# A change to a kernel

A Trainium2 kernel in Tile for eight cores. Each change is traced through the code before it is run; then its result is given, and at the end why.

## The inputs

From the reference program:

~~~python
D_MODEL = 2048
BATCH = 1
SEQ = 256
DEPTH = 1
N_HEADS = 16
N_KV_HEADS = 4
HEAD_DIM = D_MODEL // N_HEADS
GROUP = N_HEADS // N_KV_HEADS
Q_BLOCK = 128
ROPE_THETA = 10000.0
AXIS_DIM = HEAD_DIM // 2
GRID_W = 64
CONV_WIDTH = D_MODEL // 2
CONV_KERNEL = 31
D_FF = 4 * D_MODEL
PLE_DIM = 256
N_BRANCHES = 2
EPS = 1e-6
Q_W = N_HEADS * HEAD_DIM
KV_W = N_KV_HEADS * HEAD_DIM
IN_W = 2 * CONV_WIDTH + Q_W + 2 * KV_W + N_BRANCHES * D_MODEL
kernel_name = "hybrid_conformer_gqa_axial_gated_encoder_block"
_drawn_inputs = setup_float32
def setup_float32(seed: int = 0) -> dict:
    key = jax.random.key(0)
    ks = jax.random.split(key, 24)
    f32 = jnp.float32
    def nrm(k, shape, scale):
        return jax.random.normal(k, shape, f32) * scale
    def gain(k, shape):
        return 1.0 + 0.02 * jax.random.normal(k, shape, f32)
    return {
        "x": nrm(ks[0], (BATCH, SEQ, D_MODEL), 1.0),
        "p": nrm(ks[1], (DEPTH, BATCH, SEQ, PLE_DIM), 1.0),
        "norm_mix": gain(ks[2], (DEPTH, D_MODEL)),
        "w_in": nrm(ks[3], (DEPTH, D_MODEL, IN_W), D_MODEL ** -0.5),
        "w_dw": nrm(ks[4], (DEPTH, CONV_KERNEL, CONV_WIDTH), CONV_KERNEL ** -0.5),
        "conv_ln_g": gain(ks[5], (DEPTH, CONV_WIDTH)),
        "conv_ln_b": nrm(ks[6], (DEPTH, CONV_WIDTH), 0.02),
        "w_conv_proj": nrm(ks[7], (DEPTH, CONV_WIDTH, D_MODEL), CONV_WIDTH ** -0.5),
        "q_norm": gain(ks[8], (DEPTH, HEAD_DIM)),
        "k_norm": gain(ks[9], (DEPTH, HEAD_DIM)),
        "w_attn_proj": nrm(ks[10], (DEPTH, Q_W, D_MODEL), Q_W ** -0.5),
        "w_out": nrm(ks[11], (DEPTH, D_MODEL, D_MODEL), D_MODEL ** -0.5),
        "norm_ffn": gain(ks[12], (DEPTH, D_MODEL)),
        "w_ff1": nrm(ks[13], (DEPTH, D_MODEL, D_FF), D_MODEL ** -0.5),
        "w_ff2": nrm(ks[14], (DEPTH, D_FF, D_MODEL), D_FF ** -0.5),
        "norm_ple": gain(ks[15], (DEPTH, D_MODEL)),
        "w_ple_gate": nrm(ks[16], (DEPTH, D_MODEL, D_MODEL), D_MODEL ** -0.5),
        "w_ple_proj": nrm(ks[17], (DEPTH, PLE_DIM, D_MODEL), PLE_DIM ** -0.5),
        "norm_final": gain(ks[18], (D_MODEL,)),
    }
def setup_float32(seed=0):
    import zlib
    import numpy as np
    out = dict(_drawn_inputs(seed))
    spreads = {}
    factors = {'norm_mix': 7.076,
     'conv_ln_g': 28.752,
     'conv_ln_b': 29.118,
     'q_norm': 8.0,
     'k_norm': 8.0,
     'norm_ffn': 9.369,
     'norm_ple': 200.0,
     'norm_final': 22.427,
     'p': 8.0,
     'w_ple_gate': 8.0,
     'w_ple_proj': 8.0}
    for name, (base, spread) in spreads.items():
        noise = np.random.default_rng([zlib.crc32(name.encode()), seed]).standard_normal(out[name].shape)
        drawn = base * np.exp(spread * noise) if base else spread * noise
        out[name] = __import__('jax').numpy.asarray(drawn.astype(out[name].dtype))
    for name, factor in factors.items():
        out[name] = (out[name] * factor).astype(out[name].dtype)
    return out
def setup_inputs():
    return {k: jnp.asarray(v).astype(jnp.bfloat16) for k, v in setup_float32(0).items()}
~~~

## The kernel

This version passes the check below. Parts that the changes do not touch are left out, as marked.

~~~python
import contextlib
import numpy as np
import concourse.bass as bass
from concourse import mybir
P = 128
S = 256
D = 2048
KT = D // P
NT = 31
EPS = 1e-6
BF = mybir.dt.bfloat16
F16 = mybir.dt.float16
F32 = mybir.dt.float32
FR = mybir.dt.float32r
ALU = mybir.AluOpType
AF = mybir.ActivationFunctionType
AX = mybir.AxisListType.X
ENG = mybir.EngineType
GROUPS = [list(range(8))]
G3S = 2.0 ** -8
KO = list(range(0, KT, 2)) + list(range(1, KT, 2))
def input_shard_spec():
# ... lines 23 to 38 left out
def _rope_tables():
    pos = np.arange(S)
    inv = 10000.0 ** (-np.arange(0, 64, 2, dtype=np.float64) / 64)
    row = (pos // 64)[:, None] * inv[None, :]
    col = (pos % 64)[:, None] * inv[None, :]
    cos = np.concatenate([np.cos(row), np.cos(row), np.cos(col), np.cos(col)], 1)
    sin = np.concatenate([-np.sin(row), np.sin(row), -np.sin(col), np.sin(col)], 1)
    t = np.stack([cos, sin], 1).astype(np.float16)
    return t.reshape(2, P, 2, P).transpose(1, 2, 0, 3).reshape(P, 512).copy()
def kernel(tc, ins, outs):
    nc = tc.nc
    out = outs[0]
    pid = nc.sync.partition_id()
    pid_v = nc.vector.partition_id()
# ... lines 53 to 59 left out
    ):
        early = es.enter_context(tc.sbuf_pool(name="early", bufs=1))
        cur = [sb]
        def T(shape, dt, name, tag=None):
            return cur[0].tile(shape, dt, name=name, tag=tag or name)
        def E(shape, dt, name, tag=None):
            return early.tile(shape, dt, name=name, tag=tag or name)
        def bank(name):
            return pz.tile([P, 512], F32, name=name, tag="z")
        def tbank(name, dt=F32):
            return pt.tile([P, 512 if dt == F32 else 1024], dt, name=name, tag="t")
        paced = []
        def wload(dst, src, lag=4, after=None):
            i = nc.sync.dma_start(out=dst, in_=src)
            if len(paced) >= lag:
                tc.add_manual_dep(i.ins, paced[-lag].ins.name, sync_dep, reason="pace")
            if after is not None:
                tc.add_manual_dep(i.ins, after.ins.name, sync_dep, reason="behind an exchange")
            paced.append(i)
        pending = []
        def issue(n, after=None, lag=4):
            for _ in range(min(n, len(pending))):
                dst, src = pending.pop(0)
                wload(dst, src, lag, after)
                after = None
        mm = nc.tensor.matmul
        V = nc.vector
        A = nc.scalar
        G = nc.gpsimd
        x_sb = [E([P, D], BF, f"x{b}") for b in range(2)]
        wqkv = E([P, KT, 384], BF, "wqkv")
        rt = E([P, 2, 2, 2, P], F32, "rt")
        wcab = E([P, KT, 256], BF, "wcab")
        diag = E([P, NT, P], BF, "diag")
        cst_mine = T([P, 4], F32, "cst_mine")
        cst_all = T([P, 8, 4], F32, "cst_all")
        def two(shape, dt, name):
            return [T(shape, dt, f"{name}_{b}") for b in range(2)]
        kv_mine = E([P, 2, P], F16, "kv_mine")
        kv_all = E([P, 8, 2, P], F16, "kv_all")
        y_mine, y_all = two([P, P], F16, "y_mine"), two([P, 8, P], F16, "y_all")
        o_mine, o_all = two([P, 2, P], F16, "o_mine"), two([P, 8, 2, P], F16, "o_all")
        def four(shape, dt, name):
            return [two(shape, dt, f"{name}{b}") for b in range(2)]
        m_mine, m_all = four([P, P], F16, "m_mine"), four([P, 8, P], F16, "m_all")
        h2_mine, h2_all = four([P, P], F16, "h2_mine"), four([P, 8, P], F16, "h2_all")
        s2_mine, s2_all = two([P, 1], F32, "s2_mine"), two([P, 8, 1], F32, "s2_all")
        rs_all = [two([P, 8, P], F16, f"rs_all{b}") for b in range(2)]
        h3_mine = [two([P, P], F16, f"h3_mine{b}") for b in range(2)]
        h3_all = [two([P, 8, P], F16, f"h3_all{b}") for b in range(2)]
        s3_mine, s3_all = two([P, 2], F32, "s3_mine"), two([P, 8, 2], F32, "s3_all")
        x3_mine, x3_all = two([P, 256], BF, "x3_mine"), two([P, 8, 256], BF, "x3_all")
        s4_mine, s4_all = two([P, 1], F32, "s4_mine"), two([P, 8, 1], F32, "s4_all")
        shared = [cst_all, kv_all, *y_all, *o_all, *sum(m_all, []), *sum(h2_all, []), *s2_all, *rs_all[0], *rs_all[1], *h3_all[0], *h3_all[1], *s3_all, *x3_all, *s4_all]
        rowg = E([16, P], BF, "rowg")
        roww = E([NT, P], BF, "roww")
        rows = E([6, P], BF, "rows")
        tab = E([P, 2, 2, P], F16, "tab")
        gq = E([P, 2, P], BF, "gq")
        gfin = T([P, 256], BF, "gfin")
        xo_sb = E([P, 2, 256], BF, "xo_sb")
        wg = E([P, KT, 512], BF, "wg")
        idf = T([P, P], F32, "idf")
        idb = T([P, P], BF, "idb")
        idh = T([P, P], F16, "idh")
        w_in = ins["w_in"][0].rearrange("(k p) n -> p k n", p=P)
        def win(dst, col, n, k0, k1):
            wload(dst, w_in[:, k0:k1, bass.ds(col, n)])
        def load(name, kt, n, step, order=None):
            src = ins[name][0].rearrange("(k p) n -> p k n", p=P)
            n1 = min(n, 1024)
            tiles = [T([P, step, n], BF, f"{name}_{i}") for i in range(kt // step)]
            for i in order or range(kt // step):
                for c in range(0, n, n1):
                    pending.append((tiles[i][:, :, c:c + n1], src[:, i * step:(i + 1) * step, c:c + n1]))
            return lambda k: tiles[k // step][:, k % step, :]
        def loads():
            nc.sync.dma_start(out=rowg[:], in_=ins["norm_mix"][0].rearrange("(k p) -> k p", p=P))
            for c in range(2):
                for b, q in ((0, A), (1, nc.sync)):
                    q.dma_start(out=x_sb[b][:, c * 1024:c * 1024 + 1024], in_=ins["x"][0, b * P:(b + 1) * P, c * 1024:c * 1024 + 1024])
            G.memset(idf[:], 0.0)
            G.affine_select(out=idf[:], in_=idf[:], compare_op=ALU.not_equal, fill=1.0, base=0,
# ... lines 143 to 153 left out
            for c in range(2):
                win(wqkv[:, c * 8:c * 8 + 8, 256:384], pid * 128 + 4096, 128, c * 8, c * 8 + 8)
            nc.sync.dma_start(out=tab[:].rearrange("p a b c -> p (a b c)"), in_=tab_d[:, :])
            nc.sync.dma_start(out=gq[:, 0, :], in_=ins["q_norm"][0].partition_broadcast(P))
            nc.sync.dma_start(out=gq[:, 1, :], in_=ins["k_norm"][0].partition_broadcast(P))
            for w in range(2):
                for c in range(4):
                    pending.append((wg[:, c * 4:c * 4 + 4, w * 256:w * 256 + 256], w_in[:, c * 4:c * 4 + 4, bass.ds(pid * 256 + 5120 + 2048 * w, 256)]))
            wcp = load("w_conv_proj", 8, 256, 4)
            return load("w_attn_proj", KT, 256, 4), wcp, load("w_out", KT, 256, 4)
        ones = T([P, P], F32, "ones")
        onesr = T([P, P], FR, "onesr")
        mhalf = T([P, 4], F32, "mhalf")
        def rsq(ap, n):
            G.tensor_tensor(out=ap, in0=ap, in1=mhalf[:, 0:n], op=ALU.pow)
        with (
            tc.manual_schedule(engines={ENG.PE, ENG.SP, ENG.Pool, ENG.Activation, ENG.DVE}),
            tc.collective(replica_groups=GROUPS, shared_outs=[t[:] for t in shared], sems=30) as cc,
        ):
            sems = list(cc.sems)
            statj = T([P, 16], F32, "statj")
            def mean_eps(dst, src, n, scale, eps):
                V.tensor_scalar(out=statj[:, 0:n], in0=src, scalar1=scale, scalar2=eps, op0=ALU.mult, op1=ALU.add, accum_out=dst)
            def gather(dst, src, pat="R p n t -> S p R n t", **kw):
                s = sems.pop(0)
                kw = kw or dict(repeat=pat)
                inc = cc.remote_dma_broadcast_einops(dst[:], src[:], remote_sem=s, **kw)
                cc.wait_inc(s, inc, acquire=[dst[:]])
            wap, wcp, wout = loads()
            issue(3)
            wz = E([P, S], BF, "wz")
            V.memset(wz[:], 0.0)
            zw = bank("ps_warm")
            def warm(n):
                for _ in range(n):
                    mm(zw[:, 0:S], lhsT=wz[:, 0:P], rhs=wz[:], start=True, stop=True)
            warm(8)
            V.memset(ones[:], 1.0)
            V.memset(mhalf[:], -0.5)
            V.tensor_copy(onesr[:], ones[:])
            act0 = E([P, 1], F32, "act0")
            A.activation(out=act0[:], in_=ones[:, 0:1], func=AF.Tanh)
            pid_j = E([P, 1], F32, "pid_j")
            V.tensor_copy(pid_j[:], ones[:, bass.ds(pid_v, 1)])
            V.tensor_copy(idb[:], idf[:])
            V.tensor_copy(idh[:], idf[:])
            u_pad = E([P, S + NT - 1], F16, "u_pad")
            V.memset(u_pad[:], 0.0)
            cols = T([P, 64], F32, "cols")
            ps = tbank("ps_cols", BF)
            nc.tensor.transpose(ps[:, 0:16], rowg[:], idb[0:16, 0:16])
            V.tensor_copy(cols[:, 0:16], ps[:, 0:16])
# ... lines 206 to 208 left out
            def x_group(b, q, on_act):
                ps = pz.tile([P, 1024], BF, name="ps_x", tag="z")
                for j in range(4):
                    k = q * 4 + j
                    nc.tensor.transpose(ps[:, j * P:(j + 1) * P], x_sb[b][:, k * P:(k + 1) * P], idb[:])
                if not on_act:
                    V.tensor_tensor(
# ... lines 216 to 218 left out
                        op=ALU.mult)
                else:
                    for j in range(4):
                        k = q * 4 + j
                        A.activation(out=hT[:, k, b * P:(b + 1) * P], in_=ps[:, j * P:(j + 1) * P], func=AF.Copy, scale=g_mix[:, k:k + 1])
            for q, b, on_act in ((0, 0, 0), (1, 0, 1), (0, 1, 0), (1, 1, 1), (2, 0, 0), (3, 0, 1), (2, 1, 0), (3, 1, 0)):
                x_group(b, q, on_act)
            ps = tbank("ps_cols2", BF)
            nc.tensor.transpose(ps[:, 0:NT], roww[:], idb[0:NT, 0:NT])
            wdw = T([P, NT], F32, "wdw")
            V.tensor_scalar(out=wdw[:], in0=ps[:, 0:NT], scalar1=0.5, scalar2=None, op0=ALU.mult)
            rx = T([P, 2], F32, "rx")
            rx2 = T([P, 2], F32, "rx2")
            junkx = E([P, D], BF, "junkx")
            for b in range(2):
                A.activation(out=junkx[:], in_=x_sb[b][:], func=AF.Square, accum_out=rx[:, b:b + 1])
            def diags(t0, t1):
                for t in range(t0, t1):
                    V.tensor_scalar(out=diag[:, t, :], in0=idb[:], scalar1=wdw[:, t:t + 1], scalar2=None, op0=ALU.mult)
            diags(0, 22)
            V.tensor_scalar(out=rx[:], in0=rx[:], scalar1=1.0 / D, scalar2=EPS, op0=ALU.mult, op1=ALU.add)
            rsq(rx[:], 2)
            diags(22, NT)
            V.tensor_tensor(out=rx2[:], in0=rx[:], in1=rx[:], op=ALU.mult)
            V.tensor_scalar(out=rx2[:], in0=rx2[:], scalar1=1.0 / P, scalar2=None, op0=ALU.mult)
            dg = E([P, 4, P], FR, "dg")
            for b in range(2):
                V.tensor_scalar(out=dg[:, b, :], in0=idf[:], scalar1=rx[:, b:b + 1], scalar2=None, op0=ALU.mult)
            gsw = E([P, 2, P], F32, "gsw")
            g4 = gq[:].rearrange("p h (a t j) -> p (h a) t j", a=2, t=2)
            gs4 = gsw[:].rearrange("p h (a t j) -> p (h a) t j", a=2, t=2)
            def rope_table(eng, w):
                for t in range(2):
                    eng.tensor_copy(gs4[:, w * 2:w * 2 + 2, t, :], g4[:, w * 2:w * 2 + 2, 1 - t, :])
                eng.tensor_tensor(out=rt[:, w, 0, :, :], in0=tab[:, 0, :, :], in1=gq[:, w, :].unsqueeze(1).to_broadcast([P, 2, P]), op=ALU.mult)
                eng.tensor_tensor(out=rt[:, w, 1, :, :], in0=tab[:, 1, :, :], in1=gsw[:, w, :].unsqueeze(1).to_broadcast([P, 2, P]), op=ALU.mult)
            zq = bank("ps_q")
            for c in range(4):
                for b in range(2):
                    for k in range(c * 4, c * 4 + 4):
                        mm(zq[:, b * 256:b * 256 + 256], lhsT=hT[:, k, b * P:(b + 1) * P], rhs=wqkv[:, k, 0:256], start=(k == 0 and b == 0), stop=(k == KT - 1 and b == 1))
            psc = [bank("ps_c") for n in range(2)]
            def cab(n, k0=0, k1=KT):
                for k in range(k0, k1):
                    mm(psc[n][:, 0:S], lhsT=wcab[:, k, n * P:(n + 1) * P], rhs=hT[:, k, :], start=(k == 0), stop=(k == KT - 1))
            cab(1)
            cab(0, 0, 8)
            prx = tbank("ps_rx")
            mm(prx[:, 0:S], lhsT=onesr[:], rhs=dg[:, 0:2, :].rearrange("p a t -> p (a t)"), start=True, stop=True)
            cab(0, 8, KT)
            ps3 = tbank("ps_cols3", BF)
            nc.tensor.transpose(ps3[:, 0:6], rows[:], idb[0:6, 0:6])
            R = E([P, S], F32, "R")
            vt = E([P, 2, P], F16, "vt")
            qT = E([P, 2, S], F16, "qT")
            kT = E([P, S], F16, "kT")
            junk = E([P, P], BF, "junk")
            t1 = E([P, 2, 2, P], F32, "t1")
            t2 = E([P, 2, 2, P], F32, "t2")
            def swapped(b, dst, z, w, nh):
                r = rt[:, w, 1, b, :].rearrange("p (a t j) -> p a t j", a=2, t=2)
                zz = z.rearrange("p h (a t j) -> p h a t j", a=2, t=2)
                dd = dst.rearrange("p h (a t j) -> p h a t j", a=2, t=2)
                for u in range(2):
                    if nh == 1:
                        V.tensor_tensor(out=dd[:, 0, :, u, :], in0=zz[:, 0, :, 1 - u, :], in1=r[:, :, u, :], op=ALU.mult)
                    else:
                        V.tensor_tensor(out=dd[:, :, :, u, :], in0=zz[:, :, :, 1 - u, :], in1=r[:, :, u, :].unsqueeze(1).to_broadcast([P, 2, 2, 32]), op=ALU.mult)
            zq3 = zq[:].rearrange("p (b h d) -> p b h d", b=2, h=2)
# ... lines 288 to 291 left out
            for b in range(2):
                for h in range(2):
                    A.activation(out=junk[:], in_=zq3[:, b, h, :], func=AF.Square, accum_out=sq[:, b, h:h + 1])
            A.copy(R[:], prx[:, 0:S])
            V.tensor_tensor(out=sq[:], in0=sq[:], in1=rx2[:].unsqueeze(2).to_broadcast([P, 2, 2]), op=ALU.mult)
            V.tensor_scalar(out=sq[:], in0=sq[:], scalar1=EPS, scalar2=None, op0=ALU.add)
            rsq(sq[:].rearrange("p b h -> p (b h)"), 4)
            zk = bank("ps_k")
            for c in range(2):
                for b in range(2):
                    for k in range(c * 8, c * 8 + 8):
                        mm(zk[:, b * P:(b + 1) * P], lhsT=hT[:, k, b * P:(b + 1) * P], rhs=wqkv[:, k, 256:384], start=(k == 0 and b == 0), stop=(k == KT - 1 and b == 1))
            V.tensor_tensor(out=tb[:], in0=psc[1][:, 0:S], in1=R[:], op=ALU.mult)
            A.activation(out=tb[:], in_=tb[:], func=AF.Tanh, scale=0.5)
            V.tensor_tensor(out=ta[:], in0=psc[0][:, 0:S], in1=R[:], op=ALU.mult)
            V.scalar_tensor_tensor(out=u_pad[:, 15:15 + S], in0=tb[:], scalar=1.0, in1=ta[:], op0=ALU.add, op1=ALU.mult)
            for b in range(2):
                ikv = A.activation(out=kv_mine[:, b, :], in_=zk[:, b * P:(b + 1) * P], func=AF.Copy, scale=rx[:, b:b + 1])
            gather(kv_all, kv_mine)
            issue(100, after=ikv)
            pcv = bank("ps_conv")
            for t in range(NT):
                mm(pcv[:, 0:S], lhsT=diag[:, t, :], rhs=u_pad[:, t:t + S], start=(t == 0), stop=(t == NT - 1))
            V.tensor_tensor(out=sq[:], in0=sq[:], in1=rx[:].unsqueeze(2).to_broadcast([P, 2, 2]), op=ALU.mult)
            for b in range(2):
                V.tensor_copy(xo_sb[:, b, :], x_sb[b][:, bass.ds(pid_v * 256, 256)])
            V.tensor_copy(cols[:, 47:53], ps3[:, 0:6])
            g_ple = T([P, 2], F32, "g_ple")
            g_ple256 = T([P, 2], F32, "g_ple256")
            g_ffn = cols[:, 49:51]
            g_ffnh = T([P, 2], F32, "g_ffnh")
            lnh = T([P, 2], F32, "lnh")
            for o, a, f in ((g_ple, cols[:, 51:53], G3S), (g_ple256, cols[:, 51:53], G3S * 256), (g_ffnh, g_ffn, 0.5), (lnh, cols[:, 47:49], 0.5)):
                V.tensor_scalar(out=o[:], in0=a, scalar1=f, scalar2=None, op0=ALU.mult)
            rope_table(V, 0)
            rope_table(G, 1)
            V.tensor_tensor(out=t1[:], in0=zq3, in1=rt[:, 0, 0, :, :].unsqueeze(2).to_broadcast([P, 2, 2, P]), op=ALU.mult)
            for b in range(2):
                swapped(b, t2[:, b, :, :], zq3[:, b, :, :], 0, 2)
            V.tensor_tensor(out=t1[:], in0=t1[:], in1=t2[:], op=ALU.add)
            for b in range(2):
                for h in range(2):
                    A.activation(out=qn[:, b, h, :], in_=t1[:, b, h, :], func=AF.Copy, scale=sq[:, b, h:h + 1])
            kx = E([P, 2, P], F16, "kx")
            sk = E([P, 2], F32, "sk")
            kn = E([P, 2, P], F16, "kn")
            kt1 = E([P, 2, P], F32, "kt1")
            kt2 = E([P, 2, P], F32, "kt2")
            jv = pid_v // 2
            V.tensor_copy(kx[:], kv_all[:, bass.ds(jv, 1), :, :].rearrange("p o b d -> p (o b) d"))
            for b in range(2):
                V.scalar_tensor_tensor(out=junk[:], in0=kx[:, b, :], scalar=1.0, in1=kx[:, b, :], op0=ALU.mult, op1=ALU.mult, accum_out=sk[:, b:b + 1])
            V.tensor_scalar(out=sk[:], in0=sk[:], scalar1=1.0 / P, scalar2=EPS, op0=ALU.mult, op1=ALU.add)
            rsq(sk[:], 2)
            V.tensor_copy(vt[:], kv_all[:, bass.ds(jv + 4, 1), :, :].rearrange("p o b d -> p (o b) d"))
            cu = E([P, 2, S], FR, "cu")
            A.copy(cu[:, 0, :], pcv[:, 0:S])
            A.activation(out=cu[:, 1, :], in_=pcv[:, 0:S], func=AF.Square)
            V.tensor_tensor(out=kt1[:], in0=kx[:], in1=rt[:, 1, 0, :, :], op=ALU.mult)
            for b in range(2):
                swapped(b, kt2[:, b:b + 1, :], kx[:, b:b + 1, :], 1, 1)
            tg = T([P, 2, 2, S], F16, "tg")
            gt = E([P, 2, S], F32, "gt")
            psg = [bank("ps_g")]
            def gate_mm(ps, w, n, k0=0, k1=KT):
                for k in range(k0, k1):
                    mm(ps[:, n * S:(n + 1) * S], lhsT=wg[:, k, w * 256 + n * P:w * 256 + (n + 1) * P], rhs=hT[:, k, :], start=(k == 0), stop=(k == KT - 1))
            def gate_ew(ps, w):
                V.tensor_tensor(out=gt[:], in0=ps[:].rearrange("p (n t) -> p n t", n=2), in1=R[:].unsqueeze(1).to_broadcast([P, 2, S]), op=ALU.mult)
                A.activation(out=tg[:, w, :, :], in_=gt[:], func=AF.Tanh, scale=0.5)
            gate_mm(psg[0], 0, 0, 0, 5)
            pst = tbank("ps_cst")
            for b in range(2):
                for w in range(2):
                    c = (b * 2 + w) * 2
                    mm(pst[:, c:c + 2], lhsT=cu[:, w, b * P:(b + 1) * P], rhs=onesr[:, 0:2], start=True, stop=True)
            V.tensor_tensor(out=kt1[:], in0=kt1[:], in1=kt2[:], op=ALU.add)
            for b in range(2):
                V.tensor_scalar(out=kn[:, b, :], in0=kt1[:, b, :], scalar1=sk[:, b:b + 1], scalar2=None, op0=ALU.mult)
            V.tensor_copy(cst_mine[:], pst[:, 0:8].rearrange("p (c o) -> p c o", o=2)[:, :, 0])
            gather(cst_all, cst_mine, "R p f -> S p R f")
            gate_mm(psg[0], 0, 0, 5, 10)
            ps = tbank("ps_qT", F16)
# ... lines 375 to 383 left out
            st = E([P, 4], F32, "st")
            V.tensor_reduce(out=st[:], in_=cst_all[:].rearrange("p r f -> p f r"), axis=AX, op=ALU.add)
            V.tensor_scalar(out=st[:], in0=st[:], scalar1=1.0 / 1024, scalar2=None, op0=ALU.mult)
            st3 = st[:].rearrange("p (b w) -> p b w", w=2)
# ... lines 388 to 404 left out
            def softmax(b):
                V.tensor_reduce(out=mx[:, b, :], in_=pss[b][:].rearrange("p (h s) -> p h s", h=2), axis=AX, op=ALU.max)
                V.tensor_scalar(out=mx[:, b, :], in0=mx[:, b, :], scalar1=-scale, scalar2=None, op0=ALU.mult)
                for h in range(2):
                    A.activation(out=pe[b][:, h, :], in_=pss[b][:, h * S:(h + 1) * S], func=AF.Exp, bias=mx[:, b, h:h + 1], scale=scale, accum_out=l[b][:, h:h + 1])
            def inverse(b):
                V.reciprocal(l[b][:], l[b][:])
                for h in range(2):
                    if b == 1:
                        A.activation(out=dl[:, b, h, :], in_=idh[:], func=AF.Copy, scale=l[b][:, h:h + 1])
                        continue
                    V.tensor_scalar(out=dl[:, b, h, :], in0=idh[:], scalar1=l[b][:, h:h + 1], scalar2=None, op0=ALU.mult)
# ... lines 417 to 436 left out
            for kb in range(2):
# ... lines 438 to 443 left out
                if kb == 0:
                    V.tensor_copy(pT[:, kb, :, :], src)
                else:
                    A.copy(pT[:, kb, :, :], src)
            for b in range(2):
                tok = slice(b * P, (b + 1) * P)
                V.scalar_tensor_tensor(out=y_mine[b][:], in0=th[:, tok], scalar=1.0, in1=yg[:, tok], op0=ALU.add, op1=ALU.mult)
                gather(y_all[b], y_mine[b], "R p t -> S p R t")
            gate_mm(psg[1], 1, 0, 14, KT)
            gate_mm(psg[1], 1, 1, 0, 5)
            po = bank("ps_o")
            for h in range(2):
                for kb in range(2):
                    mm(po[:, h * S:(h + 1) * S], lhsT=vt[:, kb, :], rhs=pT[:, kb, h, :], start=(kb == 0), stop=(kb == 1))
            for b in range(2):
                io = A.copy(o_mine[b][:], po[:].rearrange("p (h t) -> p h t", h=2)[:, :, b * P:(b + 1) * P])
                gather(o_all[b], o_mine[b])
            xo = T([P, 2, S], F32, "xo")
            ps = tbank("ps_xo", BF)
            for b in range(2):
                for n in range(2):
                    nc.tensor.transpose(ps[:, n * S + b * P:n * S + (b + 1) * P], xo_sb[:, b, n * P:(n + 1) * P], idb[:])
            A.copy(xo[:], ps[:, 0:512].rearrange("p (n t) -> p n t", n=2))
            gate_ew(psg[0], 0)
            gate_mm(psg[1], 1, 1, 5, KT)
            xog = T([P, 2, S], F32, "xog")
            for n in range(2):
                V.tensor_scalar(out=xog[:, n, :], in0=xo[:, n, :], scalar1=g_ffn[:, n:n + 1], scalar2=None, op0=ALU.mult)
            gate_ew(psg[1], 1)
            es.close()
            late = es.enter_context(tc.sbuf_pool(name="late", bufs=1, reuse_waits="tile"))
            cur[0] = late
            wff1 = load("w_ff1", KT, 1024, 1, KO)
            p_sb = T([P, 2, 256], BF, "p_sb")
            wff2 = load("w_ff2", 8, 2048, 1)
            pending.append((p_sb[:], ins["p"][0, 0].rearrange("(b p) c -> p b c", p=P)))
            wple = load("w_ple_proj", 2, 256, 2)
            pending.append((gfin[:], ins["norm_final"][:].partition_broadcast(P)))
            wgate = load("w_ple_gate", KT, 256, 4)
            issue(2, after=io)
            x1 = [T([P, 2, P], F32, f"x1_{b}") for b in range(2)]
            mt = T([P, 4, P], F32, "mt", "fr0")
            for b in range(2):
                tok = slice(b * P, (b + 1) * P)
                pc = bank("ps_mc")
                for n in range(2):
                    for k in range(8):
                        mm(pc[:, n * P:(n + 1) * P], lhsT=wcp(k)[:, n * P:(n + 1) * P], rhs=y_all[b][:, k, :], start=(k == 0), stop=(k == 7))
                V.scalar_tensor_tensor(out=mt[:, b * 2:b * 2 + 2, :], in0=tg[:, 0, :, tok], scalar=1.0, in1=pc[:, 0:256].rearrange("p (n t) -> p n t", n=2), op0=ALU.add, op1=ALU.mult)
            for b in range(2):
                tok = slice(b * P, (b + 1) * P)
                for n in range(2):
                    pm = bank("ps_m")
                    for k in range(KT):
                        mm(pm[:, 0:P], lhsT=wap(k)[:, n * P:(n + 1) * P], rhs=o_all[b][:, k // 2, k % 2, :], start=(k == 0), stop=(k == KT - 1))
                    ma = T([P, P], F32, "ma")
                    V.scalar_tensor_tensor(out=ma[:], in0=tg[:, 1, n, tok], scalar=1.0, in1=pm[:, 0:P], op0=ALU.add, op1=ALU.mult)
                    im = V.tensor_tensor(out=m_mine[b][n][:], in0=mt[:, b * 2 + n, :], in1=ma[:], op=ALU.add)
                    gather(m_all[b][n], m_mine[b][n], "R p t -> S p R t")
                issue(1, after=im)
            x1s = [T([P, 256], F32, f"x1s_{b}")[:].rearrange("p (n t) -> p n t", n=2) for b in range(2)]
            x1t = T([P, P], F32, "x1t")
            for b in range(2):
                tok = slice(b * P, (b + 1) * P)
                px = [bank("ps_x1") for n in range(2)]
                for n in range(2):
                    for k in KO:
                        mm(px[n][:, 0:P], lhsT=wout(k)[:, n * P:(n + 1) * P], rhs=m_all[b][k % 2][:, k // 2, :], start=(k == 0), stop=(k == KT - 1))
                    ih = V.scalar_tensor_tensor(out=h2_mine[b][n][:], in0=px[n][:, 0:P], scalar=g_ffnh[:, n:n + 1], in1=xog[:, n, tok], op0=ALU.mult, op1=ALU.add)
                    gather(h2_all[b][n], h2_mine[b][n], "R p t -> S p R t")
                    if n == 0:
                        issue(1, after=ih)
                for n in range(2):
                    V.scalar_tensor_tensor(out=x1[b][:, n, :], in0=px[n][:, 0:P], scalar=0.5, in1=xo[:, n, tok], op0=ALU.mult, op1=ALU.add)
                A.activation(out=x1s[b], in_=x1[b][:], func=AF.Square)
                V.tensor_tensor(out=x1s[b][:, 0, :], in0=x1s[b][:, 0, :], in1=x1s[b][:, 1, :], op=ALU.add)
            issue(100, after=ih)
            fT = [T([P, 8, P], F16, f"fT{b}") for b in range(2)]
            R2 = [T([P, P], F32, f"R2{b}") for b in range(2)]
# ... lines 523 to 526 left out
            def ff1_part(b, n0, n1, k0, k1, kouter):
                ks = KO[k0:k1]
                it = [(n, k) for k in ks for n in range(n0, n1)] if kouter else [(n, k) for n in range(n0, n1) for k in ks]
                for n, k in it:
                    mm(pf1[b][n // 4][:, n % 4 * P:(n % 4 + 1) * P], lhsT=wff1(k)[:, n * P:(n + 1) * P], rhs=h2_all[b][k % 2][:, k // 2, :], start=(k == 0 and n % 4 == 0), stop=(k == KT - 1 and n % 4 == 3))
            def ff1_out(b, q):
                fr = T([P, 4, P], F32, "fr", f"fr{q}")
                V.scalar_tensor_tensor(out=fr[:], in0=pf1[b][q][:].rearrange("p (n t) -> p n t", n=4), scalar=0.0,
                                       in1=R2[b][:].unsqueeze(1).to_broadcast([P, 4, P]), op0=ALU.max, op1=ALU.mult)
                A.activation(out=fT[b][:, q * 4:(q + 1) * 4, :], in_=fr[:], func=AF.Square, scale=1.0 / 16)
            def s2(b):
                pst = tbank("ps_s2")
                mm(pst[:, 0:1], lhsT=x1s[b][:, 0, :], rhs=ones[:, 0:1], start=True, stop=True)
                V.tensor_copy(s2_mine[b][:], pst[:, 0:1])
                gather(s2_all[b], s2_mine[b], "R p f -> S p R f")
            def s2_post(b):
                mean_eps(r2[:, b:b + 1], s2_all[b][:].rearrange("p r o -> p (r o)"), 8, 1.0 / D, EPS)
# ... lines 544 to 575 left out
            def ff2(b, n, q):
                pf = bank("ps_f2")
                for j in range(2):
                    c = (q * 2 + j) * 2 + n
                    for k in range(8):
                        mm(pf[:, j * P:(j + 1) * P], lhsT=wff2(k)[:, c * P:(c + 1) * P], rhs=fT[b][:, k, :], start=(k == 0), stop=(k == 7))
                src = pf[:, 0:256].rearrange("p (s t) -> p s t", s=2)
                A.copy(rs_mine[b][n][:, q * 2:(q + 1) * 2, :], src)
            def rs_send(b, n):
                gather(rs_all[b][n], rs_mine[b][n], rearrange="R p S t -> S p R t")
            pleh = T([P, 2, 256], F32, "pleh")
            ppT = T([P, 2, S], BF, "ppT")
            def ple_turn():
                ps = tbank("ps_ppT", BF)
                for b in range(2):
                    for j in range(2):
                        nc.tensor.transpose(ps[:, j * S + b * P:j * S + (b + 1) * P], p_sb[:, b, j * P:(j + 1) * P], idb[:])
                A.copy(ppT[:], ps[:, 0:512].rearrange("p (n t) -> p n t", n=2))
            def ple():
                psl = tbank("ps_ple")
                for b in range(2):
                    for j in range(2):
                        mm(psl[:, b * 256:(b + 1) * 256], lhsT=ppT[:, j, b * P:(b + 1) * P], rhs=wple(j), start=(j == 0), stop=(j == 1))
                A.activation(out=pleh[:], in_=psl[:].rearrange("p (b n) -> p b n", b=2), func=AF.Copy, scale=0.5)
            def ff2_first():
                pf = [bank("ps_f2") for q in range(4)]
                for k in range(8):
                    for q in range(4):
                        for j in range(4):
                            c = q * 4 + j
                            mm(pf[q][:, j * P:(j + 1) * P], lhsT=wff2(k)[:, c * P:(c + 1) * P], rhs=fT[0][:, k, :], start=(k == 0 and j == 0), stop=(k == 7 and j == 3))
                for q in range(4):
                    p3 = pf[q][:].rearrange("p (s n t) -> p s n t", s=2, n=2)
                    for n in range(2):
                        dst = rs_mine[0][n][:, q * 2:(q + 1) * 2, :]
                        if q % 2 == 0:
                            V.tensor_copy(dst, p3[:, :, n, :])
                        else:
                            A.copy(dst, p3[:, :, n, :])
                for n in range(2):
                    gather(rs_all[0][n], rs_mine[0][n], rearrange="R p S t -> S p R t")
            x2c = {}
            def reduce_x2(b, n):
                pxs = T([P, P], F32, f"pxs{(b + n) % 2}")
                V.tensor_reduce(out=pxs[:], in_=rs_all[b][n][:].rearrange("p r t -> p t r"), axis=AX, op=ALU.add)
                V.scalar_tensor_tensor(out=h3_mine[b][n][:], in0=pxs[:], scalar=g_ple256[:, n:n + 1], in1=x1g[b][:, n, :], op0=ALU.mult, op1=ALU.add)
                gather(h3_all[b][n], h3_mine[b][n], "R p t -> S p R t")
                x2c[b, n] = T([P, P], F32, f"x2c{b}{n}")
                V.scalar_tensor_tensor(out=x2c[b, n][:], in0=pxs[:], scalar=256.0, in1=x1[b][:, n, :], op0=ALU.mult, op1=ALU.add)
            def turn_x2(b, n):
                cs = slice(n * P, (n + 1) * P)
                pxt = tbank("ps_x2t")
                nc.tensor.transpose(pxt[:, 0:P], x2c[b, n][:], idf[:])
                A.copy(x2t[b][:, cs], pxt[:, 0:P])
                A.activation(out=junk3[:, cs], in_=pxt[:, 0:P], func=AF.Square, accum_out=s3_mine[b][:, n:n + 1])
            def sum_x2(b, n):
                cs = slice(n * P, (n + 1) * P)
                px = tbank("ps_x2")
                for r in range(8):
                    mm(px[:, 0:P], lhsT=idh[:], rhs=rs_all[b][n][:, r, :], start=(r == 0), stop=(r == 7))
                V.scalar_tensor_tensor(out=h3_mine[b][n][:], in0=px[:, 0:P], scalar=g_ple256[:, n:n + 1], in1=x1g[b][:, n, :], op0=ALU.mult, op1=ALU.add)
                gather(h3_all[b][n], h3_mine[b][n], "R p t -> S p R t")
                pxt = tbank("ps_x2t")
                for r in range(8):
                    mm(pxt[:, 0:P], lhsT=rs_all[b][n][:, r, :], rhs=idh[:], start=(r == 0), stop=(r == 7))
                V.scalar_tensor_tensor(out=x2t[b][:, cs], in0=pxt[:, 0:P], scalar=256.0, in1=x1t[:], op0=ALU.mult, op1=ALU.add)
                A.activation(out=junk3[:, cs], in_=x2t[b][:, cs], func=AF.Square, accum_out=s3_mine[b][:, n:n + 1])
            def s3_send(b):
                gather(s3_all[b], s3_mine[b], "R p f -> S p R f")
            r3 = [T([P, 1], F32, f"r3{b}") for b in range(2)]
            th3 = [T([P, 256], F32, f"th3{b}") for b in range(2)]
            def stat3(b):
                mean_eps(r3[b][:], s3_all[b][:].rearrange("p r o -> p (r o)"), 16, 4 * G3S * G3S / D, 4 * G3S * G3S * EPS)
                rsq(r3[b][:], 1)
            pgs = {}
            def gate_mms(b, n):
                if n == 0:
                    pgs[b] = bank("ps_gate")
                for r in range(8):
                    mm(pgs[b][:, 0:256], lhsT=h3_all[b][n][:, r, :], rhs=wgate(r * 2 + n), start=(n == 0 and r == 0), stop=(n == 1 and r == 7))
            def gate_tanh(b):
                A.activation(out=th3[b][:], in_=pgs[b][:, 0:256], func=AF.Tanh, scale=r3[b][:])
            def gate_out(b):
                x3 = T([P, 256], F32, "x3")
                V.scalar_tensor_tensor(out=x3[:], in0=th3[b][:], scalar=1.0, in1=pleh[:, b, :], op0=ALU.add, op1=ALU.mult)
                V.tensor_tensor(out=x3[:], in0=x3[:], in1=x2t[b][:], op=ALU.add)
                V.tensor_tensor(out=x3_mine[b][:], in0=x3[:], in1=gfin[:], op=ALU.mult)
                A.activation(out=junk3[:], in_=x3[:], func=AF.Square, accum_out=s4_mine[b][:])
                gather(s4_all[b], s4_mine[b], "R p f -> S p R f")
                gather(x3_all[b], x3_mine[b], "R p f -> S p R f")
            r4 = T([P, 2], F32, "r4")
            def stat4(b):
                r = r4[:, b:b + 1]
                mean_eps(r, s4_all[b][:].rearrange("p r o -> p (r o)"), 8, 1.0 / D, EPS)
                rsq(r, 1)
            def final(b):
                r = r4[:, b:b + 1]
                ot = T([P, D], BF, f"ot{b}")
                src = x3_all[b][:].rearrange("p r f -> p (r f)")
                for c, (c0, c1) in enumerate(((0, 768), (768, 1472), (1472, D))):
                    dst = out[0, b * P:(b + 1) * P, c0:c1]
                    if c < 2:
                        V.tensor_scalar(out=ot[:, c0:c1], in0=src[:, c0:c1], scalar1=r, scalar2=None, op0=ALU.mult)
                        nc.sync.dma_start(out=dst, in_=ot[:, c0:c1])
                    else:
                        A.activation(out=ot[:, c0:c1], in_=src[:, c0:c1], func=AF.Copy, scale=r)
                        A.dma_start(out=dst, in_=ot[:, c0:c1])
            ff2_first()
            ff2(1, 0, 0)
            ple_turn()
            ff2(1, 0, 1)
            ff2(1, 0, 2)
            ple()
            ff2(1, 0, 3)
            reduce_x2(0, 0)
            rs_send(1, 0)
            reduce_x2(0, 1)
            for q in range(2):
                ff2(1, 1, q)
# ... lines 695 to 719 left out
~~~

## The check

Each version is built for the chip and then run in the instruction-level simulator with its race detector on. The run must end, and the outputs must be finite and agree with the reference within bounds. A version can fail by a data race, a semaphore race, a deadlock, NaN or inf, wrong values, a read of memory that it has not written, or a refusal by the build. The simulator fills memory that was never written with NaN and refuses most reads of bytes that still belong to an earlier tile. Tile gives a tile its slot at its first write; tiles of one tag take their slots in the order in which the code first writes them, while other ready work may be reordered; a deadlock over slots is found when the kernel is built.

## Change 1, to the kernel above

~~~diff
--- before.py
+++ after.py
@@ -7,6 +7,9 @@
 D = 2048
 KT = D // P
 NT = 31
+POOL_TAPS = (0, 1, 2)
+DVE_TAPS = (28, 29, 30)
+PE_TAPS = range(3, 28)
 EPS = 1e-6
 BF = mybir.dt.bfloat16
 F16 = mybir.dt.float16
@@ -108,8 +111,8 @@
         h3_mine = [two([P, P], F16, f"h3_mine{b}") for b in range(2)]
         h3_all = [two([P, 8, P], F16, f"h3_all{b}") for b in range(2)]
         s3_mine, s3_all = two([P, 2], F32, "s3_mine"), two([P, 8, 2], F32, "s3_all")
-        x3_mine, x3_all = two([P, 256], BF, "x3_mine"), two([P, 8, 256], BF, "x3_all")
-        s4_mine, s4_all = two([P, 1], F32, "s4_mine"), two([P, 8, 1], F32, "s4_all")
+        x3_mine, x3_all = two([P, 2, P], BF, "x3_mine"), two([P, 2, 8, P], BF, "x3_all")
+        s4_mine, s4_all = two([P, 2], F32, "s4_mine"), two([P, 8, 2], F32, "s4_all")
         shared = [cst_all, kv_all, *y_all, *o_all, *sum(m_all, []), *sum(h2_all, []), *s2_all, *rs_all[0], *rs_all[1], *h3_all[0], *h3_all[1], *s3_all, *x3_all, *s4_all]
         rowg = E([16, P], BF, "rowg")
         roww = E([NT, P], BF, "roww")
@@ -168,7 +171,7 @@
             G.tensor_tensor(out=ap, in0=ap, in1=mhalf[:, 0:n], op=ALU.pow)
         with (
             tc.manual_schedule(engines={ENG.PE, ENG.SP, ENG.Pool, ENG.Activation, ENG.DVE}),
-            tc.collective(replica_groups=GROUPS, shared_outs=[t[:] for t in shared], sems=30) as cc,
+            tc.collective(replica_groups=GROUPS, shared_outs=[t[:] for t in shared], sems=32) as cc,
         ):
             sems = list(cc.sems)
             statj = T([P, 16], F32, "statj")
@@ -235,10 +238,10 @@
             def diags(t0, t1):
                 for t in range(t0, t1):
                     V.tensor_scalar(out=diag[:, t, :], in0=idb[:], scalar1=wdw[:, t:t + 1], scalar2=None, op0=ALU.mult)
-            diags(0, 22)
+            diags(3, 22)
             V.tensor_scalar(out=rx[:], in0=rx[:], scalar1=1.0 / D, scalar2=EPS, op0=ALU.mult, op1=ALU.add)
             rsq(rx[:], 2)
-            diags(22, NT)
+            diags(22, 28)
             V.tensor_tensor(out=rx2[:], in0=rx[:], in1=rx[:], op=ALU.mult)
             V.tensor_scalar(out=rx2[:], in0=rx2[:], scalar1=1.0 / P, scalar2=None, op0=ALU.mult)
             dg = E([P, 4, P], FR, "dg")
@@ -301,20 +304,31 @@
                 for b in range(2):
                     for k in range(c * 8, c * 8 + 8):
                         mm(zk[:, b * P:(b + 1) * P], lhsT=hT[:, k, b * P:(b + 1) * P], rhs=wqkv[:, k, 256:384], start=(k == 0 and b == 0), stop=(k == KT - 1 and b == 1))
+            for b in range(2):
+                V.tensor_copy(xo_sb[:, b, :], x_sb[b][:, bass.ds(pid_v * 256, 256)])
             V.tensor_tensor(out=tb[:], in0=psc[1][:, 0:S], in1=R[:], op=ALU.mult)
             A.activation(out=tb[:], in_=tb[:], func=AF.Tanh, scale=0.5)
             V.tensor_tensor(out=ta[:], in0=psc[0][:, 0:S], in1=R[:], op=ALU.mult)
             V.scalar_tensor_tensor(out=u_pad[:, 15:15 + S], in0=tb[:], scalar=1.0, in1=ta[:], op0=ALU.add, op1=ALU.mult)
+            acc = [E([P, S], F32, f"acc{i}") for i in range(2)]
+            def tap(eng, a, t, first):
+                u = u_pad[:, t:t + S]
+                if first:
+                    eng.tensor_scalar(out=a[:], in0=u, scalar1=wdw[:, t:t + 1], scalar2=None, op0=ALU.mult)
+                else:
+                    eng.scalar_tensor_tensor(out=a[:], in0=u, scalar=wdw[:, t:t + 1], in1=a[:], op0=ALU.mult, op1=ALU.add)
+            for i, t in enumerate(POOL_TAPS):
+                tap(G, acc[0], t, i == 0)
+            for i, t in enumerate(DVE_TAPS[:2]):
+                tap(V, acc[1], t, i == 0)
             for b in range(2):
                 ikv = A.activation(out=kv_mine[:, b, :], in_=zk[:, b * P:(b + 1) * P], func=AF.Copy, scale=rx[:, b:b + 1])
             gather(kv_all, kv_mine)
-            issue(100, after=ikv)
+            issue(13, after=ikv)
             pcv = bank("ps_conv")
-            for t in range(NT):
-                mm(pcv[:, 0:S], lhsT=diag[:, t, :], rhs=u_pad[:, t:t + S], start=(t == 0), stop=(t == NT - 1))
+            for t in PE_TAPS:
+                mm(pcv[:, 0:S], lhsT=diag[:, t, :], rhs=u_pad[:, t:t + S], start=(t == PE_TAPS[0]), stop=(t == PE_TAPS[-1]))
             V.tensor_tensor(out=sq[:], in0=sq[:], in1=rx[:].unsqueeze(2).to_broadcast([P, 2, 2]), op=ALU.mult)
-            for b in range(2):
-                V.tensor_copy(xo_sb[:, b, :], x_sb[b][:, bass.ds(pid_v * 256, 256)])
             V.tensor_copy(cols[:, 47:53], ps3[:, 0:6])
             g_ple = T([P, 2], F32, "g_ple")
             g_ple256 = T([P, 2], F32, "g_ple256")
@@ -329,6 +343,8 @@
             for b in range(2):
                 swapped(b, t2[:, b, :, :], zq3[:, b, :, :], 0, 2)
             V.tensor_tensor(out=t1[:], in0=t1[:], in1=t2[:], op=ALU.add)
+            V.tensor_tensor(out=acc[0][:], in0=acc[0][:], in1=acc[1][:], op=ALU.add)
+            tap(V, acc[0], DVE_TAPS[2], False)
             for b in range(2):
                 for h in range(2):
                     A.activation(out=qn[:, b, h, :], in_=t1[:, b, h, :], func=AF.Copy, scale=sq[:, b, h:h + 1])
@@ -345,9 +361,9 @@
             rsq(sk[:], 2)
             V.tensor_copy(vt[:], kv_all[:, bass.ds(jv + 4, 1), :, :].rearrange("p o b d -> p (o b) d"))
             cu = E([P, 2, S], FR, "cu")
-            A.copy(cu[:, 0, :], pcv[:, 0:S])
-            A.activation(out=cu[:, 1, :], in_=pcv[:, 0:S], func=AF.Square)
             V.tensor_tensor(out=kt1[:], in0=kx[:], in1=rt[:, 1, 0, :, :], op=ALU.mult)
+            V.tensor_tensor(out=cu[:, 0, :], in0=pcv[:, 0:S], in1=acc[0][:], op=ALU.add)
+            A.activation(out=cu[:, 1, :], in_=cu[:, 0, :], func=AF.Square)
             for b in range(2):
                 swapped(b, kt2[:, b:b + 1, :], kx[:, b:b + 1, :], 1, 1)
             tg = T([P, 2, 2, S], F16, "tg")
@@ -480,7 +496,7 @@
             wple = load("w_ple_proj", 2, 256, 2)
             pending.append((gfin[:], ins["norm_final"][:].partition_broadcast(P)))
             wgate = load("w_ple_gate", KT, 256, 4)
-            issue(2, after=io)
+            issue(4, after=io)
             x1 = [T([P, 2, P], F32, f"x1_{b}") for b in range(2)]
             mt = T([P, 4, P], F32, "mt", "fr0")
             for b in range(2):
@@ -650,36 +666,45 @@
             pgs = {}
             def gate_mms(b, n):
                 if n == 0:
-                    pgs[b] = bank("ps_gate")
-                for r in range(8):
-                    mm(pgs[b][:, 0:256], lhsT=h3_all[b][n][:, r, :], rhs=wgate(r * 2 + n), start=(n == 0 and r == 0), stop=(n == 1 and r == 7))
+                    pgs[b] = [bank("ps_gate") for h in range(2)]
+                for h in range(2):
+                    for r in range(8):
+                        mm(pgs[b][h][:, 0:P], lhsT=h3_all[b][n][:, r, :], rhs=wgate(r * 2 + n)[:, h * P:(h + 1) * P], start=(n == 0 and r == 0), stop=(n == 1 and r == 7))
             def gate_tanh(b):
-                A.activation(out=th3[b][:], in_=pgs[b][:, 0:256], func=AF.Tanh, scale=r3[b][:])
+                for h in range(2):
+                    A.activation(out=th3[b][:, h * P:(h + 1) * P], in_=pgs[b][h][:, 0:P], func=AF.Tanh, scale=r3[b][:])
             def gate_out(b):
-                x3 = T([P, 256], F32, "x3")
-                V.scalar_tensor_tensor(out=x3[:], in0=th3[b][:], scalar=1.0, in1=pleh[:, b, :], op0=ALU.add, op1=ALU.mult)
-                V.tensor_tensor(out=x3[:], in0=x3[:], in1=x2t[b][:], op=ALU.add)
-                V.tensor_tensor(out=x3_mine[b][:], in0=x3[:], in1=gfin[:], op=ALU.mult)
-                A.activation(out=junk3[:], in_=x3[:], func=AF.Square, accum_out=s4_mine[b][:])
+                x3 = [T([P, P], F32, f"x3{h}") for h in range(2)]
+                cs = [slice(h * P, (h + 1) * P) for h in range(2)]
+                for h in range(2):
+                    V.scalar_tensor_tensor(out=x3[h][:], in0=th3[b][:, cs[h]], scalar=1.0, in1=pleh[:, b, cs[h]], op0=ALU.add, op1=ALU.mult)
+                for h in range(2):
+                    V.tensor_tensor(out=x3[h][:], in0=x3[h][:], in1=x2t[b][:, cs[h]], op=ALU.add)
+                for h in range(2):
+                    V.tensor_tensor(out=x3_mine[b][:, h, :], in0=x3[h][:], in1=gfin[:, cs[h]], op=ALU.mult)
+                    A.activation(out=junk3[:, cs[h]], in_=x3[h][:], func=AF.Square, accum_out=s4_mine[b][:, h:h + 1])
+                gather(x3_all[b][:, 0, :, :], x3_mine[b][:, 0, :], "R p f -> S p R f")
                 gather(s4_all[b], s4_mine[b], "R p f -> S p R f")
-                gather(x3_all[b], x3_mine[b], "R p f -> S p R f")
+                gather(x3_all[b][:, 1, :, :], x3_mine[b][:, 1, :], "R p f -> S p R f")
             r4 = T([P, 2], F32, "r4")
             def stat4(b):
                 r = r4[:, b:b + 1]
-                mean_eps(r, s4_all[b][:].rearrange("p r o -> p (r o)"), 8, 1.0 / D, EPS)
+                mean_eps(r, s4_all[b][:].rearrange("p r o -> p (r o)"), 16, 1.0 / D, EPS)
                 rsq(r, 1)
             def final(b):
                 r = r4[:, b:b + 1]
                 ot = T([P, D], BF, f"ot{b}")
-                src = x3_all[b][:].rearrange("p r f -> p (r f)")
-                for c, (c0, c1) in enumerate(((0, 768), (768, 1472), (1472, D))):
-                    dst = out[0, b * P:(b + 1) * P, c0:c1]
+                src = x3_all[b][:].rearrange("p h r f -> p r h f")
+                for c, (c0, c1) in enumerate(((0, 3), (3, 6), (6, 8))):
+                    dst = out[0, b * P:(b + 1) * P, c0 * 256:c1 * 256]
+                    o = ot[:, c0 * 256:c1 * 256]
+                    o4 = o.rearrange("p (r h f) -> p r h f", h=2, f=P)
                     if c < 2:
-                        V.tensor_scalar(out=ot[:, c0:c1], in0=src[:, c0:c1], scalar1=r, scalar2=None, op0=ALU.mult)
-                        nc.sync.dma_start(out=dst, in_=ot[:, c0:c1])
+                        V.tensor_scalar(out=o4, in0=src[:, c0:c1, :, :], scalar1=r, scalar2=None, op0=ALU.mult)
+                        nc.sync.dma_start(out=dst, in_=o)
                     else:
-                        A.activation(out=ot[:, c0:c1], in_=src[:, c0:c1], func=AF.Copy, scale=r)
-                        A.dma_start(out=dst, in_=ot[:, c0:c1])
+                        A.activation(out=o4, in_=src[:, c0:c1, :, :], func=AF.Copy, scale=r)
+                        A.dma_start(out=dst, in_=o)
             ff2_first()
             ff2(1, 0, 0)
             ple_turn()
~~~

### Trace

1. Hunks in order.
 - Constants: POOL_TAPS 0–2, DVE_TAPS 28–30, PE_TAPS 3–27.
 - x3_mine becomes [P,2,P], x3_all [P,2,8,P], s4_mine [P,2], s4_all [P,8,2].
 - sems goes from 30 to 32.
 - diags covers 3–21 and 22–27.
 - The xo_sb copies move up. acc[0..1] are new in `early`, with taps on Pool and DVE. issue(100) becomes issue(13). The conv matmuls into pcv are cut to 25.
 - acc is summed and tap 30 is added on DVE.
 - cu[:,0] comes from a DVE add, and its square reads cu.
 - issue(2) becomes issue(4) after the pool change.
 - gate_mms takes two "z" banks per b. gate_tanh and gate_out work by halves. x3 goes in two gathers, stat4 uses 16 columns, and final uses a permuted source.

2. Semaphores. `s = sems.pop(0)` runs once per gather. The calls visible or implied by the buffers are kv 1, cst 1, y 2, o 2, m 4, h2 4, s2 2, rs 4, h3 4, s3 2, s4 2, x3 2, which makes 30, the old constant. x3 now pops twice per b, so x3 takes 4 and the total is 32. `sems=32` matches, each gather has its own semaphore, and no wait can be met by another gather's increments.

3. Tap arithmetic. The old loop covered t = 0..30. The new sets are {0,1,2}, {3..27} and {28,29,30}, each tap once. The first matmul has t=3 and start true, since PE_TAPS[0] is 3; t=15 has neither flag; t=27 has stop. diag slices 3..27 are written by diags(3,22) and diags(22,28). Slices 0–2 and 28–30 stay unwritten, and the printed reader indexes only PE_TAPS. The scalar is wdw[:, t:t+1], the same halved weight that diag holds.
 u_pad is 256+30 = 286 columns wide. Tap 30 reads 30..285, in bounds, over memset zeros and the new data at 15..270.

4. acc ordering. Pool: t=0 does `eng.tensor_scalar(out=a[:]...` and so writes acc[0] first, then t=1 and t=2 accumulate in place. DVE: t=28 writes acc[1], t=29 adds. Later `V.tensor_tensor(out=acc[0][:], in0=acc[0][:], in1=acc[1][:]` joins them and tap 30 adds to acc[0].
 Could DVE read acc[0] while Pool still writes it? The accesses go through tiles, so their dependencies are tracked and a wait is generated. Pool's taps stay on one partition each, so the Trainium skill's warning about different Q7 cores is not met: a core reads only partitions it wrote itself. DVE's back-to-back read-after-write is not safe merely by queue order, but the tracked RAW dependence supplies the wait.

5. Operand legality of the taps. Pool reads u_pad (fp16 SBUF), wdw (fp32 SBUF) and acc (fp32 SBUF); no PSUM. `G.tensor_scalar` with a pointer scalar is ordinary. Is `G.scalar_tensor_tensor` accepted on Pool? The printed kernel uses this form only on V. The Trainium skill does not say whether Pool has it; it describes Pool as software kernels for elementwise work, with no rule against this one. This stays open as a build risk.

6. cu. `V.tensor_tensor(out=cu[:, 0, :], in0=pcv[:, 0:S], in1=acc[0][:]` has one PSUM input and one SBUF input, within the one-PSUM-input limit. `A.activation(out=cu[:, 1, :], in_=cu[:, 0, :]` reads a value DVE has just written, a tracked dependence. The pst matmuls then take the full sum and its square.
 Does anything still read pcv as the complete convolution? Lines 388 to 404 and 417 to 436 are left out, and the normalization lies there; no printed line reads pcv later. Not decided by printed code.

7. Does the DVE add close a cycle? DVE reaches it after the acc sum (Pool taps, needing u_pad), the kx copy (kv gather, sent after ACT's kv_mine), rsq(sk) and rope_table(G,1). On Pool the order is rsq(sq), taps, rope table, rsq(sk). Each predecessor needs only earlier DVE or ACT work. PE has finished pcv before gate_mm, and even if gate_mm waited for a bank still held by pcv, the add needs no later PE instruction. No cycle.

8. xo_sb. The moved copies read x_sb, loaded at the start, at pid_v*256, and write xo_sb; its printed reader is the ps_xo transpose much later. Closed.

9. Weight queue. loads() appends wg 8, w_conv_proj 2, w_attn_proj 4, w_out 4, so 18. issue(3) leaves 15; issue(13) leaves 2, the last two w_out tiles. After es.close(), wff1 and the others append behind them. issue(4, after=io) sends those two and then two wff1 tiles, the same two wff1 tiles as before.
 The w_out tiles were made by T while cur[0] was sb, so their first write comes after `late` opens but in the still open sb pool, as gfin's does. Readers wout(2*4..) are the ps_x1 matmuls, written after issue(4), so each read follows its write. The final issue(100) drains the rest.

10. Space. acc adds 2 × 1024 B in `early`. sb grows by about 64 B through s4_all. In `late` x3 is 1024 B before and 2 × 512 B after. The total cannot be formed because tile lines are left out. The late weights alone, 16×2048 + 8×4096 + 8192 + 1024 = 74752 B, plus ot 8192 B and the activations, exceed the printed `early` tiles, so the 2 KiB probably does not set the peak.

11. Gate banks. For n=0 two banks are taken, h=0 and h=1. Each bank's first matmul (n=0, r=0) has start; n=1, r=7 has stop. The groups lie in separate banks, so neither start clears the other's bits. The rhs slice h*128..h*128+127 matches th3's columns.
 Could two more banks deadlock? pz holds at least four, since ff2_first interleaves writes to four live banks. If the b=1 gate follows the b=0 gate, its banks at worst await gate_tanh(0), which needs gate_mms(0,1), earlier on PE. The call order is left out; with ff2 holding one bank at a time no printed line forms a cycle.

12. gate_out and exchange. x3[h] is written by the first loop, added to x2t, then multiplied by gfin into x3_mine[b][:,h,:]. ACT's accumulators fill s4_mine columns 0 and 1 before the s4 gather. The gather destinations x3_all[b][:,0,:,:] and [:,1,:,:] are disjoint [P,8,P] blocks, sources [P,P]. `dst[:]` on an access pattern is plain slicing. Each wait acquires its own half, and final's source spans both, so it depends on both. A partial view of a shared output is new here; the full tile is in `shared`.

13. stat4 and final. s4_all flattens to 16 columns and statj is 16 wide, as s3 already needs. If eps is summed with every column, 16e-6 against 8e-6 is negligible beside a mean square of the large scaled x3.
 final: c=0 covers r 0..2, columns 0..767; c=1 768..1535; c=2 1536..2047. Element (r,h,f) goes to r*256+h*128+f, the right column; the source is at h*1024+r*128+f. Three free dims fit the 4-D layout. Output coverage is complete.

14. Weighing. Nothing printed is certain to fail. The open points are the Pool scalar_tensor_tensor (build refusal) and an unseen pcv reader (wrong values). The riskiest new access, DVE's read of acc[0] after Pool, is closed by the tracked join `V.tensor_tensor(out=acc[0][:], in0=acc[0][:]...`. A pass is forecast, with refusal the main alternative.

Verdict before the run: it passes the check (chance of passing: 73 in 100).

### Result

The version was refused by the build.

~~~text
ValueError: I-494: Engine Pool is invalid for TensorScalarPtr instruction. Must be DVE. A scalar_tensor_tensor runs only on the Vector engine (DVE), and the compiler refuses the program. Use nc.vector.scalar_tensor_tensor
~~~

## Trying a fix

Step 5 left this open: I-494 says Engine Pool is invalid for TensorScalarPtr, since `tap(G, acc[0], t, i == 0)` reaches `eng.scalar_tensor_tensor` for taps 1 and 2. The Pool taps need a multiply and an add in an accepted form, as `rope_table(G, 1)` and `rsq` use.

~~~diff
--- before.py
+++ after.py
@@ -312,7 +312,13 @@
             V.scalar_tensor_tensor(out=u_pad[:, 15:15 + S], in0=tb[:], scalar=1.0, in1=ta[:], op0=ALU.add, op1=ALU.mult)
             acc = [E([P, S], F32, f"acc{i}") for i in range(2)]
+            prod = E([P, S], F32, "prod")
             def tap(eng, a, t, first):
                 u = u_pad[:, t:t + S]
-                if first:
+                if eng is G:
+                    o = a if first else prod
+                    G.tensor_tensor(out=o[:], in0=u, in1=wdw[:, t:t + 1].to_broadcast([P, S]), op=ALU.mult)
+                    if not first:
+                        G.tensor_tensor(out=a[:], in0=a[:], in1=prod[:], op=ALU.add)
+                elif first:
                     eng.tensor_scalar(out=a[:], in0=u, scalar1=wdw[:, t:t + 1], scalar2=None, op0=ALU.mult)
                 else:
~~~

Pool now runs only `tensor_tensor` for taps 0 to 2, with the weight broadcast along the row, so no scalar_tensor_tensor is left on it; DVE taps stay. `prod` adds 1024 B to `early`, probably below the peak, and its reuse between taps is tracked. Faults that the refusal may have hidden weigh more: the partial gathers into `x3_all`, 32 semaphores, and a reader of `pcv` in left-out lines. Chance of passing: 70 in 100.

The patched version passed the check.

The run confirms the cure for the check: the build accepts Pool's broadcast multiplies and adds, and all 31 taps still count. The patched version was not run on a chip. Tap 0 also gave up its `tensor_scalar`. Taps 1 and 2 now take two instructions each. The gathers, the 32 semaphores and a reader of `pcv`, partly a guess at left-out lines, raised no failure.

## Why change 1 failed

The deciding rule comes from the message: a scalar_tensor_tensor runs only on the Vector engine. Before the change each printed scalar_tensor_tensor was issued on `V`, and the printed Pool compute was `memset`, `affine_select`, `tensor_tensor` and `tensor_copy`. The convolution ran on PE alone, through `diag`, so no tap depended on what Pool accepts.

On a chip. The build refuses this version, so no program exists and nothing reaches a chip.

The trace in hindsight. Step 5 went wrong. It asked "Is `G.scalar_tensor_tensor` accepted on Pool?", found no rule and left it as "a build risk", and step 14 still forecast a pass; its "Nothing printed is certain to fail" was false, since the printed Pool call was certain to be refused. It put weight on software kernels doing elementwise work, which does not show that every vector instruction exists on Pool. Its claim that "`G.tensor_scalar` with a pointer scalar is ordinary" was unsupported too: no printed Pool line before the change has that form, and the patched version removes that call as well. The printed code gave the warning: `rope_table` also takes its engine as a parameter but issues only `tensor_copy` and `tensor_tensor`; `tap` alone passes a scalar_tensor_tensor to an engine chosen that way.

Step 4's point that the skill's warning about different Q7 cores is not met stands: it relied on cores reading only their own partitions, which holds for these operands, all 128 partitions from start 0; the order of the in-place taps on Pool comes from the tracked dependences and their waits. Step 8 stands as well: the moved copies' order was checked against the later transpose, which suffices. Step 7's sentence "Each predecessor needs only earlier DVE or ACT work" was false as written: `kv_mine` is read from `zk` and `u_pad` comes from `psc`, both PE results, and the `kx` copy also waits for the peers' pushes. Those PE matmuls come earlier in the code, so the finding of no cycle does not rest on it. Step 7 also put `rsq(sk)` before the DVE add; no DVE instruction up to that add reads its result, which the `kn` multiply takes afterwards, so the add does not wait for it.

Step 6's other suspicion, a later reader of `pcv` alone, is not borne out: the patched version still computes six taps in `acc`, outside `pcv`, and it passes. The counts of 32 semaphores and 31 taps in steps 2 and 3 hold.

To carry over. When a change passes the engine as a parameter, list each instruction that each engine will receive; a scalar_tensor_tensor runs only on `nc.vector`, so one handed to `nc.gpsimd` is refused, even where the plain `tensor_tensor` add on Pool is accepted.
